# A change to a kernel

A Trainium2 kernel in raw Bass. Each change is traced through the code before it is run; then its result is given, and at the end why.

## The inputs

From the reference program:

~~~python
D_MODEL = 1024
BATCH = 1
SEQ = 256
DEPTH = 1
GRID_W = 64
CTX_LEN = 256
N_MIXERS = 4
N_MOD = 6
EPS = 1e-6
FFN_HIDDEN = -(-8 * D_MODEL // (3 * 256)) * 256
GLA_HEADS = 4
GLA_QK = D_MODEL // 2
GLA_VD = D_MODEL
GLA_DK = GLA_QK // GLA_HEADS
GLA_DV = GLA_VD // GLA_HEADS
GLA_RANK = 16
GLA_GATE_NORM = 16.0
GLA_CHUNK = 64
GLA_IN = 2 * GLA_QK + GLA_VD + D_MODEL + 2 * GLA_RANK
HY_SHORT = 3
HY_BANDS = 16
HY_EMB = 1 + 2 * HY_BANDS
HY_FILTER_DIM = 64
HY_DECAY_TARGET = 1e-2
HY_FAST_DECAY = 0.3
HY_SLOW_DECAY = 1.5
ML_HEADS = 4
ML_INNER = 2 * D_MODEL
ML_DH = ML_INNER // ML_HEADS
ML_BLOCK = 4
ML_NBLOCKS = ML_INNER // ML_BLOCK
ML_CONV = 3
ML_CHUNK = 64
S5_GROUP = 16
S5_GROUPS = D_MODEL // S5_GROUP
S5_STATE = 64
S5_DT_MIN = 1e-3
S5_DT_MAX = 1e-1
N_GLA = (DEPTH + 3) // N_MIXERS
N_HY = (DEPTH + 2) // N_MIXERS
N_ML = (DEPTH + 1) // N_MIXERS
N_S5 = DEPTH // N_MIXERS
CHUNK = 64
A_HEADS = 8
A_DK = 128
A_DV = 128
A_CONV = 4
A_W = A_HEADS * A_DV
B_HEADS = 16
def setup_inputs(seed=0):
    out = dict(first_inputs(seed))
    for name, value in second_inputs(seed + 1).items():
        if name != "x":
            out[name + "_2"] = value
    return out
def setup_inputs(seed=0):
    import zlib
    import numpy as np
    out = dict(_drawn_inputs(seed))
    spreads = {}
    factors = {'gla_norm_g': 5.529,
     'b_ada_2': 3.086,
     'b_gate_2': 8.0,
     'a_log_2': 5.908,
     'norm_a_2': 8.0,
     'rel_bias_2': 5.005,
     'ln1_b_2': 2.781,
     'b_conv_ffn_2': 7.932,
     'ln2_b_2': 2.849}
    for name, (base, spread) in spreads.items():
        noise = np.random.default_rng([zlib.crc32(name.encode()), seed]).standard_normal(out[name].shape)
        drawn = base * np.exp(spread * noise) if base else spread * noise
        out[name] = jnp.asarray(drawn.astype(out[name].dtype))
    for name, factor in factors.items():
        out[name] = (out[name] * factor).astype(out[name].dtype)
    return out
~~~

## The kernel

This version passes the check below. Parts that the changes do not touch are left out, as marked.

~~~python
from contextlib import ExitStack
import concourse.bass as bass
from concourse import mybir
import numpy as np
F32 = mybir.dt.float32
F32R = mybir.dt.float32r
I32 = mybir.dt.int32
ALU = mybir.AluOpType
ACT = mybir.ActivationFunctionType
AX_X = mybir.AxisListType.X
P = 128
D = 1024
KT = D // P
T = 256
CHUNK = 64
HALF = 1024
NCH = T // CHUNK
FFN = 2816
FT = FFN // P
GH, GDK, GDV = 4, 128, 256
DH, DDK = 8, 128
BH, BDH = 16, 64
REL = 320
EPS_RMS, EPS_LN = 1e-6, 1e-5
# ... lines 25 to 37 stand in the diff
    for layer, pattern, count in LAYERS:
        first[layer] = (count_of["S"], turn)
        for n in range(count):
            for kind in pattern:
                laid.append((kind, LAID[layer] + n if kind == "S" and layer in LAID else count_of[kind]))
                stream.append((kind, count_of[kind]))
                count_of[kind] += 1
        turn += {"gla_k": 2 * count, "gla_v": 2 * count, "mod_first": 0, "mods": 0, "ffn_out": 4, "ffn_out_rest": 0, "band_v": 2 * count,
                 "down": 4, "gates": count + BH // 4}.get(layer, count)
    return laid, first, stream
COLUMNS = [("c", 8), ("c_ctx", 8), ("mod_b", 48), ("norm_g", 32), ("gla_b_gate", 8), ("gla_norm_g", 2),
# ... lines 49 to 55 left out
N_SPLIT = sum(count * pattern.count("S") for _, pattern, count in LAYERS)
N_ROWS = 8
RELEASE = {"S": "parts_ready", "R": "row_product", "A": "accumulated"}
# ... lines 59 to 90 left out
def two_blocks(nc, panels, x, ctx_x, columns, c_rows, w_glr, w_gate, w_beta_a, head_rows, rel_bias, out):
    _, first, stream = plan_stream()
    place = {entry: n for n, entry in enumerate(stream)}
    with ExitStack() as ctx:
        def sb(name, shape, dt=F32, scope=ctx):
            return scope.enter_context(nc.sbuf_tensor(name, shape, dt))
        signals = {}
        def S(name):
            if name not in signals:
                signals[name] = ctx.enter_context(nc.semaphore(name))
            return signals[name]
        PB = ctx.enter_context(nc.psum_tensor("panel_banks", [P, TURNS, 512], F32))
        MB = ctx.enter_context(nc.psum_tensor("work_banks", [P, 4, 512], F32))
# ... lines 104 to 109 left out
        ones = sb("ones", [P, T])
# ... lines 111 to 125 left out
        dec = sb("g_decay", [P, 8, 4])
# ... lines 127 to 134 left out
        def col(name, i=0, n=1):
            return cols[:, COL[name] + i:COL[name] + i + n]
        with ExitStack() as scope:
            hhi = sb("act_hi", [P, 16, T], F32R, scope)
# ... lines 139 to 160 left out
        with ExitStack() as scope:
            take = arena("gla_work", WORK, scope)
            g_q = take(GH, T)
            g_k = take(GH, 2 * T)
            g_v = take(4, D)
            g_r = take(KT, T)
            g_x = take(8, 2 * T)
            g_a = take(GH, 4, T, at_=take.at[0] - 4096)
            e_at = take.at[0]
            g_q1 = take(8, T)
            g_k1 = take(8, T)
            resets = take(8 * T, at_=e_at + 2048)
            g_soft = take(8, 2 * T)
            g_k3 = take(8, T, at_=e_at + 4096)
            g_q3 = take(8, T, at_=e_at + 6144)
            s_at = take.at[0]
            g_q2 = take(2, GH, P)
            g_k2 = take(2, GH, P)
            g_o = take(GH, 2, T)
# ... lines 180 to 186 left out
            g_sq = take(GH, 2, T, at_=e_at + 2048)
            g_rs = take(GH, T, at_=e_at + 4096)
# ... lines 189 to 306 left out
        def _(pe):
# ... lines 308 to 314 left out
            def take_turn():
                t = turn[0]
                turn[0] += 1
                if t >= TURNS:
                    pe.wait_ge(S("panel_evacuated"), t - TURNS + 1)
                return t % TURNS
            def three_pass(out_, weights, moving, start, stop):
                (a_hi, a_lo), (b_hi, b_lo) = weights, moving
                for p, (a, b) in enumerate(((a_hi, b_hi), (a_hi, b_lo), (a_lo, b_hi))):
# ... lines 324 to 326 left out
            def quarter(j, h, m, b, x_unit, nf=1, ready=None):
                o = PB[:, b[m], :] if nf == 2 else PB[:, b[0], m * T:m * T + T]
                for k in range(4 * h, 4 * h + 4):
# ... lines 330 to 332 left out
                    ins = three_pass(o, tuple(w[:, w0:w0 + P] for w in parts_of(j, k)),
                                     tuple(v[:, x_unit(k):x_unit(k) + nf, :] for v in (hhi, hlo)),
# ... lines 335 to 343 left out
            def token_quarter(j, h, n, b, x_unit, tile):
                unit, t0 = tile
                for k in range(4 * h, 4 * h + 4):
                    ins = three_pass(PB[:, b, (n % 2) * 256:(n % 2) * 256 + 256],
                                     tuple(v[:, x_unit(k) + unit, t0:t0 + P] for v in (hhi, hlo)),
# ... lines 349 to 351 left out
            def token_panel(j, x_unit, tiles):
                b = [take_turn() for _ in range(len(tiles) // 2)]
                for h in range(2):
                    open_half(j, h)
                    for n, tile in enumerate(tiles):
                        ins = token_quarter(j, h, n, b[n // 2], x_unit, tile)
                    ins.then_inc(S("multiplied"), 1)
            def row_product(a):
                if a >= TURNS:
                    pe.wait_ge(S("rows_read"), a - TURNS + 1)
                for h in range(2):
                    u = 2 * place[("R", a)] + h
                    pe.wait_ge(S(f"landed{u % RAW}"), 16 * (u // RAW + 1))
                    for k in range(4):
                        ins = pe.matmul(PB[0:2, a % TURNS, 0:256], cact[:, 0:2, 4 * h + k],
# ... lines 367 to 380 left out
            for k in range(KT):
                if k % 4 == 0:
                    pe.wait_ge(S("input_squares"), k // 4 + 1)
                ins = pe.matmul(MB[:, 0, :], ones[:, 0:P], sq1[:, k, :], start=(k == 0), stop=(k == KT - 1))
# ... lines 385 to 396 left out
            pair = lambda k: 2 * k
            j = 0
            panel(j, pair, 2, "h1_lo")
            j += 1
            pe.wait_ge(S("gate_w_landed"), 32)
            pe.wait_ge(S("glr_ready"), 1)
            for i in range(8):
                if i >= 3:
                    pe.wait_ge(S("gate_biased"), i - 2)
                pe.matmul(MB[:, i % 3, :], wgp[:, i * P:i * P + P], glr, start=True, stop=True)\
                    .then_inc(S("gate_sum"), 1)
            panel(j, pair, 2)
            j += 1
# ... lines 410 to 465 stand in the diff
                    ins = pe.matmul(MB[:, bank, 0:T], ones[:, 0:P], src[:, k, :], start=(k == 0),
                                    stop=(k == KT - 1))
                if r == 3:
                    ins.then_inc(S(signal), 1)
            single = lambda k: k
            turn[0] = first["gla_out"][1]
            pe.wait_ge(S("gla_read"), 4)
            for n in range(4):
                panel(j, single, ready=None if n else "gla_lo")
                j += 1
                if n == 0:
                    pe.wait_ge(S("gla_factor"), 2)
# ... lines 478 to 487 left out
            def project_hidden(j, first_turn, name):
                turn[0] = first_turn
                banks = []
                for i in range(11):
                    for h in range(2):
# ... lines 493 to 495 left out
                        for m in range(KT):
                            if f == 0 and m % 2 == 0:
                                banks.append(take_turn())
                            ins = three_pass(PB[:, banks[m // 2], (m % 2) * T:(m % 2) * T + T],
# ... lines 500 to 509 left out
            for i in range(12):
                panel(j, single, ready=None if i else "h3_lo")
                j += 1
                if i:
                    continue
# ... lines 515 to 521 left out
            def qk_norm(part):
# ... lines 523 to 526 left out
                for b in range(4):
                    ins = pe.matmul(MB[:, b, :], ones[:, 0:P], sq3[:, part * 8 + 2 * b:part * 8 + 2 * b + 2, :],
# ... lines 529 to 557 left out
            for n, row in enumerate((2, 0, 3)):
# ... lines 559 to 563 left out
            for n, row in enumerate((2, 0)):
# ... lines 565 to 573 left out
            steps = [("A", None, s_u), ("N2", s_nt, s_n), ("N2T", s_n, s_nt), ("T2", s_n, None), ("N4", s_nt, s_n),
# ... lines 575 to 577 left out
            for t in range(2):
# ... lines 579 to 581 left out
                for h in range(DH):
                    for n, rhs in enumerate((qkv, kb)):
# ... lines 584 to 589 left out
                for p, (name, lhs, rhs) in enumerate(steps):
                    for sem, count in SOLVE_WAITS[p]:
                        pe.wait_ge(S(sem), count + t * SOLVE_COUNTS[sem])
                    bank = 2 * (p % 2)
# ... lines 594 to 655 left out
            pe.wait_ge(S("panel_evacuated"), first["gates"][1])
# ... lines 657 to 672 left out
            def band_out(h):
# ... lines 674 to 677 left out
                o = PB[r, out_bank[0], (h // 2 % 2) * T:(h // 2 % 2) * T + T]
# ... lines 679 to 719 left out
        def _(act):
            def exp_table():
                act.preload_act_table_set("natural_log_exp_and_others")
# ... lines 723 to 731 left out
            def then(ins):
                steps[0] += 1
                ins.then_inc(S("act_step"), 1)
                act.wait_ge(S("act_step"), steps[0])
            def upper_half(v):
                while done[0] <= min(v, 2 * N_SPLIT - 1):
                    v_, (j, h) = done[0], divmod(done[0], 2)
                    u = 2 * place[("S", j)] + h
                    act.wait_ge(S(f"landed{u % RAW}"), 16 * (u // RAW + 1))
                    if v_ >= PARTS:
                        act.wait_ge(S("multiplied"), v_ - PARTS + 1)
                    act.activation(whi[:, v_ % PARTS, :], raw[:, u % RAW, :], ACT.Copy)\
                        .then_inc(S("upper_ready"), 1)
                    done[0] += 1
            def upper_parts(j):
                upper_half(2 * j + 1)
            def product(j):
                upper_half(2 * j + 4)
                act.wait_ge(S("multiplied"), 2 * j + 2)
            def factor(out_, sums, n, which, name):
                then(act.activation(out_, sums, ACT.Ln, scale=1.0 / n, bias=eps[:, which:which + 1]))
                act.activation(out_, out_, ACT.Exp, scale=-0.5).then_inc(S(name), 1)
# ... lines 754 to 758 left out
            exp_table()
            act.wait_ge(S("x_landed"), 32)
            act.wait_ge(S("constants"), CONSTANTS)
            for k in (0, 4):
                act.activation(sq1[:, k:k + 4, 0:T], xt[:, k:k + 4], ACT.Square)
                act.activation(sq1[:, k:k + 4, T:2 * T], xc[:, k:k + 4], ACT.Square).then_inc(S("input_squares"), 1)
            for a in range(N_ROWS):
                if a == TURNS:
                    act.wait_ge(S("norm_sum"), 1)
                    factor(rs[:], MB[:, 0, :], D, 0, "norm_factor")
                act.wait_ge(S("row_product"), 2 * a + 2)
                act.activation(mod_rows[:, a, :], PB[0:2, a % TURNS, 0:256], ACT.Copy).then_inc(S("rows_read"), 1)
            upper_parts(0)
            def h1_upper(k):
                act.wait_ge(S("h1_ready"), k + 1)
                act.activation(hhi[:, 2 * k:2 * k + 2, :].rearrange("p a b -> p (a b)"), h1[:, k, :], ACT.Copy)\
# ... lines 775 to 783 left out
            h1_upper(KT - 1)
            widen_c(1)
            exp_table()
            upper_parts(1)
            turn = 0
            def bank():
                nonlocal turn
                turn += 1
# ... lines 792 to 814 stand in the diff
            act.activation(g_q1, g_q1, ACT.Exp, scale=1 / 16).then_inc(S("gate_exp"), 1)
# ... lines 816 to 854 stand in the diff
                    if bias is None:
                        ins = act.activation(hhi[:, base + k, :], src(k), ACT.Copy)
# ... lines 857 to 863 stand in the diff
                    f = 2 * r + m
                    ins = act.activation(y1[:, f, :], b[:, m * T:m * T + T], ACT.Identity, scale=scale[:, f:f + 1])
                ins.then_inc(S("panel_evacuated"), 1)
            act.wait_ge(S("gains_ready"), 1)
            for i in range(4):
                if i < 2:
                    product(j)
                act.wait_ge(S("multiplied"), 2 * j + 2)
                evacuate_scaled(bank(), i, gcol)
                if i < 3:
                    upper_parts(j + 2)
# ... lines 875 to 880 left out
            factor(rs[:, 0:T], MB[:, 0, 0:T], D, 0, "norm_factor")
            for r in range(4):
                act.wait_ge(S("x_new"), r + 1)
                act.activation(sq2[:, 2 * r:2 * r + 2, :], xt[:, 2 * r:2 * r + 2, :], ACT.Square)\
                    .then_inc(S("squares"), 1)
            upper_parts(j + 1)
            act.wait_ge(S("norm_sum"), 3)
            factor(rs[:, 0:T], MB[:, 0, 0:T], D, 0, "norm_factor")
            upper_tiles("h2_scaled", lambda k: h2[:, k, :], "h2_hi", bias=lambda k: modc[:, 24 + k, 0:1])
            widen_c(2)
            def hidden_upper(i, name):
                act.wait_ge(S(name), i + 1)
                act.activation(fhi[:, i, :], f_g[:, i % 2, :], ACT.Copy).then_inc(S("panel_evacuated"), 1)
            for i in range(22):
                product(j)
                act.activation(f_s[:, i % 2, :], bank()[:, 0:T], ACT.Silu).then_inc(S("hidden_silu"), 1)
                upper_parts(j + 2)
# ... lines 898 to 901 left out
            exp_table()
            for i in range(11):
                upper_parts(j + 2)
                j += 1
            act.wait_ge(S("multiplied"), 2 * j)
            banks = [bank() for _ in range(4)]
            for r in range(4):
                act.activation(sq2[:, 2 * r:2 * r + 2, :], pair(banks[r]), ACT.Square).then_inc(S("squares"), 1)
            act.wait_ge(S("gains_ready"), 2)
            for r in range(4):
# ... lines 912 to 915 left out
                ins.then_inc(S("panel_evacuated"), 1)
            act.wait_ge(S("norm_sum"), 4)
            factor(rs[:, 0:T], MB[:, 0, 0:T], D, 0, "norm_factor")
            upper_tiles("h3_ready", lambda k: h3[:, k, :], "h3_hi")
# ... lines 920 to 922 left out
            exp_table()
            then(act.activation(hm[:, 4, :], hm[:, 1, :], ACT.Abs))
            then(act.activation(hm[:, 4, :], hm[:, 4, :], ACT.Exp, scale=-1.0))
# ... lines 926 to 929 left out
            for i in range(12):
                product(j)
                b = bank()
                for m in range(2):
                    ins = act.activation(cy[:, i % 2, m, :], b[:, m * T:m * T + T], ACT.Identity,
                                         scale=col("conv_a_2", 72 + 2 * i + m))
                ins.then_inc(S("conv_begun"), 1)
                upper_parts(j + 2)
                act.wait_ge(S("conv_done"), i + 1)
                act.activation(qkv[:, 2 * i:2 * i + 2, :], cy[:, i % 2, :, :], ACT.Silu)\
                    .then_inc(S("panel_evacuated"), 1)
                j += 1
            for i in range(4):
                product(j)
                act.activation(zs[:, 2 * i:2 * i + 2, :], pair(bank()), ACT.Silu).then_inc(S("panel_evacuated"), 1)
                upper_parts(j + 2)
                if i < 2:
                    act.wait_ge(S("panel_evacuated"), first["z"][1])
                    act.activation(sq3[:, 8 * i:8 * i + 8, :], qkv[:, 8 * i:8 * i + 8, :], ACT.Square)\
# ... lines 949 to 951 left out
            def tend(step):
                while 2 * taken[0] + 2 <= tended(step):
                    g = taken[0]
                    upper_half(2 * j + g + PARTS)
                    if g % 2 and g < 24:
# ... lines 957 to 960 left out
                        act.activation(dst, pair(bank()), ACT.Copy, scale=BDH ** -0.5 if i < 4 else 1.0)\
                            .then_inc(S("panel_evacuated"), 1)
                    taken[0] += 1
            exp_table()
            all_banks = MB[:].rearrange("p a b -> p (a b)")
            act.wait_ge(S("qk_sums"), 1)
            factor(rs2, all_banks, 1, 0, "qk_factor")
# ... lines 968 to 970 left out
            factor(rs2, all_banks, 1, 0, "qk_factor")
# ... lines 972 to 988 left out
            for c in range(NCH):
# ... lines 990 to 994 left out
                act.activation(vn[rows, :], flat(MB[rows, 2:4, :]), ACT.Copy).then_inc(S("v_new"), 1)
# ... lines 996 to 998 left out
                act.activation(odq[:, :, cs], b, ACT.Square).then_inc(S("delta_squares"), 1)
                act.activation(od[:, :, cs], b, ACT.Copy).then_inc(S("panel_evacuated"), 1)
# ... lines 1001 to 1008 left out
            def evacuate_gates(i):
# ... lines 1010 to 1014 left out
                ins.then_inc(S("panel_evacuated"), 1)
# ... lines 1016 to 1021 left out
            for h in range(BH):
# ... lines 1023 to 1027 left out
                act.activation(bpt[:, h % 2, :], MB[:, 2 + h % 2, 0:384], ACT.Copy).then_inc(S("probs_turned"), 1)
# ... lines 1029 to 1032 left out
                if h % 4 == 3:
                    act.wait_ge(S("band_out"), h + 1)
                    act.activation(ob[:, 2 * g:2 * g + 2, :], pair(bank()), ACT.Copy).then_inc(S("panel_evacuated"), 1)
# ... lines 1036 to 1040 left out
            act.activation(flat(hhi[:, 8:16, :]), flat(od), ACT.Copy).then_inc(S("oa_hi"), 1)
# ... lines 1042 to 1044 left out
            act.wait_ge(S("panel_evacuated"), first["branch_a"][1])
            act.activation(ga, ga, ACT.Sigmoid).then_inc(S("gates_open"), 1)
            exp_table()
            act.activation(flat(hhi[:, 0:8, :]), flat(ob), ACT.Copy).then_inc(S("ob_hi"), 1)
# ... lines 1049 to 1052 left out
            for dst in (ya, yb):
                for i in range(4):
                    product(j)
                    act.activation(dst[:, 2 * i:2 * i + 2, :], pair(bank()), ACT.Copy)\
                        .then_inc(S("panel_evacuated"), 1)
# ... lines 1058 to 1064 left out
            for i in range(4):
# ... lines 1066 to 1071 left out
                ins.then_inc(S("panel_evacuated"), 1)
                upper_parts(j + 2)
                j += 1
            def layer_norm(count, name, dst, done_name):
                act.wait_ge(S("ln_sum"), count)
                act.activation(rs[:, 0:T], MB[:, 0, 0:T], ACT.Copy, scale=1.0 / D).then_inc(S("ln_mean"), 1)
                for r in range(4):
                    act.wait_ge(S("ln_centred"), 4 * count + r - 3)
                    act.activation(sq2[:, 2 * r:2 * r + 2, :], y3[:, 2 * r:2 * r + 2, :], ACT.Square)\
                        .then_inc(S("ln_squares"), 1)
                act.wait_ge(S("ln_var"), count)
                factor(rs[:, T:2 * T], MB[:, 1, 0:T], D, 1, "ln_factor")
                for k in range(KT):
                    act.wait_ge(S("ln_scaled"), 8 * (count - 1) + k + 1)
                    act.activation(dst[:, k, :], y3[:, k, :], ACT.Identity, bias=col(name, k))\
# ... lines 1087 to 1089 left out
            def h4_upper(k):
                act.wait_ge(S("h4_ready"), k + 1)
                act.activation(hhi[:, k, :], h2[:, k, :], ACT.Copy).then_inc(S("h4_hi"), 1)
# ... lines 1093 to 1095 left out
            for i in range(22):
                product(j)
                b = bank()
                for m in range(2):
                    ins = act.activation(f_u[:, i % 2, m, :], b[:, m * T:m * T + T], ACT.Identity,
                                         scale=col("conv_ffn_2", 88 + 22 * m + i),
                                         bias=col("b_conv_ffn_2", 22 * m + i))
                ins.then_inc(S("up_begun"), 1)
                upper_parts(j + 2)
# ... lines 1105 to 1110 left out
            exp_table()
            for i in range(11):
                upper_parts(j + 2)
                j += 1
            act.wait_ge(S("multiplied"), 2 * j)
            for r in range(4):
                b = bank()
# ... lines 1118 to 1121 left out
                ins.then_inc(S("panel_evacuated"), 1)
            layer_norm(2, "ln2_b_2", f_out, "out_ready")
        @block.vector
        def _(dve):
            done = [0]
            steps = [0]
            def then(ins):
                steps[0] += 1
                ins.then_inc(S("dve_step"), 1)
                dve.wait_ge(S("dve_step"), steps[0])
            def lower_half(v):
                while done[0] <= min(v, 2 * N_SPLIT - 1):
                    v_, (j, h) = done[0], divmod(done[0], 2)
                    u = 2 * place[("S", j)] + h
                    dve.wait_ge(S("upper_ready"), v_ + 1)
                    dve.tensor_tensor(wlo[:, v_ % PARTS, :], raw[:, u % RAW, :],
                                      whi[:, v_ % PARTS, :].bitcast(F32), ALU.subtract)\
                        .then_inc(S("parts_ready"), 1)
                    done[0] += 1
            def lower_parts(j):
                lower_half(2 * j + 1)
# ... lines 1143 to 1146 left out
            def over_tokens(v, n=T):
                return v.unsqueeze(2).to_broadcast([v.shape[0], v.shape[1], n])
            def over_tiles(v, n):
                return v.unsqueeze(1).to_broadcast([v.shape[0], n, v.shape[1]])
            fed = [0]
            def accumulate(count=1):
                for _ in range(count):
                    n = fed[0]
                    fed[0] += 1
                    if n in (0, 16):
                        dve.wait_ge(S("c_wide"), 1 + n // 16)
                    for h in range(2):
                        u = 2 * place[("A", n)] + h
                        dst = modc[:, 16 + 2 * n + h, 0:1] if n < 16 else mod2[:, 2 * n - 32 + h:2 * n - 31 + h]
                        dve.wait_ge(S(f"landed{u % RAW}"), 16 * (u // RAW + 1))
                        dve.tensor_tensor_reduce(raw[:, u % RAW, :], raw[:, u % RAW, :], cwide[:], 1.0, 0.0,
                                                 ALU.mult, ALU.add, dst).then_inc(S("accumulated"), 1)
# ... lines 1164 to 1166 left out
            lower_parts(0)
            dve.wait_ge(S("rows_turned"), 1)
            then(dve.tensor_tensor(modc[:, 0:16, :], MB[:, 1, 0:32].rearrange("p (a b) -> p a b", b=2),
                                   over_tokens(col("mod_b", 0, 16), 2), ALU.add))
            for s in range(2):
                ins = dve.scalar_tensor_tensor(sc_a[:, s, :], modc[:, 8:16, s], 1.0, col("norm_g", 0, 8),
                                               ALU.add, ALU.mult)
            then(ins)
            dve.wait_ge(S("norm_factor"), 1)
            def h1_lower(k):
                dve.wait_ge(S("h1_hi"), k + 1)
                lower(flat(hlo[:, 2 * k:2 * k + 2, :]), h1[:, k, :], flat(hhi[:, 2 * k:2 * k + 2, :]), "h1_lo")
            for k in range(KT):
                for s in range(2):
                    dve.scalar_tensor_tensor(h1[:, k, s * T:s * T + T], (xt[:], xc)[s][:, k, :],
                                             sc_a[:, s, k:k + 1], rs[:, s * T:s * T + T], ALU.mult, ALU.mult)\
                        .then_inc(S("h1_scaled"), 1)
                if k >= 2:
                    h1_lower(k - 2)
            h1_lower(6)
# ... lines 1187 to 1193 stand in the diff
                    .then_inc(S("gate_biased"), 1)
            lower_parts(2)
            dve.wait_ge(S("constants"), GLA_CONSTANTS)
            for d in range(2):
                dve.wait_ge(S("gate_soft"), d + 1)
                x4, e4 = flat(g_x[:, 4 * d:4 * d + 4, :]), flat(g_soft[:, 4 * d:4 * d + 4, :])
# ... lines 1200 to 1206 stand in the diff
                edge = lat[:, :, tile, P - 1 if d == 0 else 0]
                dve.tensor_tensor(g_q1[:, 4 * d:4 * d + 4, :].rearrange("p h (t c) -> p h t c", c=P), lat,
                                  lat[:, :, :, mid:mid + 1].to_broadcast([P, GH, 2, P]), ALU.subtract)
                of = dec[:, 4 * d:4 * d + 4, :]
                dve.tensor_copy(of[:, :, 0:2], lat[:, :, :, mid])
                dve.tensor_tensor(of[:, :, 2], lat[:, :, 1 - tile, mid], edge, ALU.subtract)
# ... lines 1213 to 1221 stand in the diff
            then(ins)
# ... lines 1223 to 1241 stand in the diff
                dve.tensor_tensor(g_q2[:, d], g_q1[:, 4 * d:4 * d + 4, qt:qt + P],
                                  of[:, :, 2:3].to_broadcast([P, GH, P]), ALU.mult)
# ... lines 1244 to 1255 stand in the diff
                diag = g_a[:, :, b, b * P:b * P + P]
# ... lines 1257 to 1276 stand in the diff
                if bias is None:
                    ins = dve.tensor_tensor(lo, src, hi, ALU.subtract)
                else:
                    ins = dve.scalar_tensor_tensor(lo, src, bias, hi, ALU.add, ALU.subtract)
                ins.then_inc(S(name + "_lo"), 1)
            def staggered(make, split, behind=2, n=KT):
                for k in range(n + behind):
                    if k < n:
                        make(k)
# ... lines 1286 to 1294 stand in the diff
                if i < 3:
                    lower_parts(j + 2)
                j += 1
            def group(v, r):
                return v[:, 2 * r:2 * r + 2, :]
            def add_normed(r):
                dve.wait_ge(S("dve_step"), steps[0])
                dve.tensor_tensor(group(xt, r), group(xt, r), group(y1, r), ALU.add).then_inc(S("x_new"), 1)
# ... lines 1303 to 1308 left out
            then(dve.scalar_tensor_tensor(sc_a[:, 0, :], modc[:, 32:40, 0], 1.0, col("norm_g", 16, 8),
                                          ALU.add, ALU.mult))
            dve.wait_ge(S("panel_evacuated"), 22)
# ... lines 1312 to 1314 left out
            lower_parts(j + 1)
            dve.wait_ge(S("x_new"), 4)
            dve.wait_ge(S("norm_factor"), 3)
            staggered(lambda k: dve.scalar_tensor_tensor(h2[:, k, :], xt[:, k, :], sc_a[:, 0, k:k + 1],
                                                         rs[:, 0:T], ALU.mult, ALU.mult)
                      .then_inc(S("h2_scaled"), 1),
                      lambda k: lower_tile(k, h2[:, k, :], "h2", bias=modc[:, 24 + k, 0:1]))
            def hidden_lower(i, evacuated, name):
                dve.wait_ge(S("panel_evacuated"), evacuated + i + 1)
                lower(flo[:, i, :], f_g[:, i % 2, :], fhi[:, i, :], name)
            t0 = first["ffn_in"][1]
            accumulate()
            for i in range(22):
                if i >= 2:
                    dve.wait_ge(S("hidden_lo"), i - 1)
                accumulate()
                lower_half(2 * j + 4)
                dve.wait_ge(S("hidden_silu"), i + 1)
                dve.tensor_tensor(f_g[:, i % 2, :], f_s[:, i % 2, :], PB[:, (t0 + i) % TURNS, T:2 * T], ALU.mult)\
                    .then_inc(S("hidden_gated"), 1)
                lower_parts(j + 2)
# ... lines 1336 to 1339 left out
            for i in range(11):
                if i < 1:
                    accumulate()
                lower_parts(j + 2)
                j += 1
                if i == 1:
                    dve.wait_ge(S("accumulated"), 80)
                    then(dve.tensor_tensor(modc[:, 40:48, 0], modc[:, 40:48, 0], col("mod_b", 40, 8), ALU.add))
                    dve.tensor_tensor(gcol[:], modc[:, 40:48, 0], col("norm_g", 24, 8), ALU.mult)\
                        .then_inc(S("gains_ready"), 1)
                    then(dve.tensor_tensor(mod2[:], mod2[:], col("b_ada_2", 0, 48), ALU.add))
                    then(dve.tensor_scalar(sc_a[:, 1, :], mod2[:, 8:16], 1.0, None, ALU.add))
            dve.wait_ge(S("panel_evacuated"), first["qkv"][1])
# ... lines 1353 to 1359 left out
            staggered(make_h3, lambda k: lower_tile(k, h3[:, k, :], "h3"), behind=1)
# ... lines 1361 to 1364 left out
            then(dve.scalar_tensor_tensor(hm[:, 6, :], hm[:, 1, :], 0.0, hm[:, 4, :], ALU.max, ALU.add))
            then(dve.tensor_scalar(hm[:, 1, :], hm[:, 6, :], hrow[:, 0:1], -1.0, ALU.mult, ALU.mult))
            for c in range(NCH):
                cs = slice(c * CHUNK, c * CHUNK + CHUNK)
                ins = dve.tensor_tensor_scan(hm[:, 2, cs], ones[0:DH, 0:CHUNK], hm[:, 1, cs], 0.0,
                                             ALU.mult, ALU.add)
            then(ins)
            rows = hm[:, 2, :].rearrange("p (c t) -> p c t", t=CHUNK)
            dve.tensor_tensor(hm[:, 5, :].rearrange("p (c t) -> p c t", t=CHUNK),
                              rows[:, :, CHUNK - 1:CHUNK].to_broadcast([DH, NCH, CHUNK]), rows, ALU.subtract)\
# ... lines 1375 to 1377 left out
            for i in range(12):
                lower_half(2 * j + 4)
                dve.wait_ge(S("conv_begun"), i + 1)
                b = PB[:, (t0 + i) % TURNS, :]
                for s in range(1, 4):
                    for m in range(2):
                        o = cy[:, i % 2, m, s:T]
                        ins = dve.scalar_tensor_tensor(o, b[:, m * T:m * T + T - s],
                                                       col("conv_a_2", 24 * (3 - s) + 2 * i + m), o,
                                                       ALU.mult, ALU.add)
                    if s < 3:
                        then(ins)
                ins.then_inc(S("conv_done"), 1)
                lower_parts(j + 2)
                j += 1
            for i in range(4):
                lower_parts(j + 2)
                j += 1
            taken = [0]
            def tend(step):
                while 2 * taken[0] + 2 <= tended(step):
                    lower_half(2 * j + taken[0] + PARTS)
# ... lines 1400 to 1462 left out
            for c in range(NCH):
# ... lines 1464 to 1484 left out
                dve.wait_ge(S("panel_evacuated"), first["band_v"][1] + 2 * c + 2)
# ... lines 1486 to 1524 left out
            def merge(i):
                dve.wait_ge(S("panel_evacuated"), first["branch_b"][1] + i + 1)
                then(dve.tensor_tensor(group(yb, i), group(yb, i), ga[:, 8 + 2 * i:10 + 2 * i, :], ALU.mult))
                dve.tensor_tensor(group(ya, i), group(ya, i), group(yb, i), ALU.add).then_inc(S("merged"), 1)
            def residual(turn, r):
                dve.wait_ge(S("panel_evacuated"), turn + r + 1)
# ... lines 1531 to 1541 left out
            dve.wait_ge(S("panel_evacuated"), first["branch_b"][1])
# ... lines 1543 to 1614 left out
def _lay_out(inputs):
# ... lines 1616 to 1627 left out
    gla, w2 = a["gla_w_in"][0], a["w_in_2"][0]
# ... lines 1629 to 1663 left out
~~~

## The check

Each version is built for the chip and then run in the instruction-level simulator with its race detector on. The run must end, and the outputs must be finite and agree with the reference within bounds. A version can fail by a data race, a semaphore race, a deadlock, NaN or inf, wrong values, a read of memory that it has not written, or a refusal by the build. The simulator fills memory that was never written with NaN and refuses most reads of bytes that still belong to an earlier tile. The race detector takes semaphore waits and drains, with what follows from them, as order. Queue order serves between TensorE's matmuls and transposes, except in the row-tile case below; on another engine it does not order a compute instruction's write after an earlier compute instruction's read, whatever the distance. It also counts as data races, when nothing orders them, two engines on one PSUM bank and 32-partition quadrant, reads included; two matmuls from different row tiles of one tiling mode into one bank and quadrant; and two Pool instructions in which different Q7 cores both read or both write the same 16 partitions, the cores being counted from each operand's start partition. A wait on an engine's compute instruction covers its earlier compute instructions. Most reads of SBUF or PSUM bytes last written under another tensor's name are refused, padding included.

## Change 1, to the kernel above

~~~diff
--- before.py
+++ after.py
@@ -25,13 +25,13 @@
 ALPHA = 2.0 ** 0.25
 NEG = -1e30
 RAW, PARTS, TURNS = 6, 4, 4
-LAYERS = [("mod_first", "R", 8), ("gla_k", "S", 2), ("gla_q", "S", 2), ("gla_r", "S", 2), ("gla_r_rest", "SA", 2),
-          ("gla_v", "SAA", 4), ("mods", "A", 2), ("gla_out", "SA", 4), ("ffn_in", "SA", 22),
+LAYERS = [("mod_first", "R", 8), ("gla_k", "S", 2), ("gla_q", "S", 2), ("gla_r", "S", 4),
+          ("gla_v", "SAA", 4), ("mods", "A", 4), ("gla_out", "SA", 4), ("ffn_in", "SA", 22),
           ("ffn_out", "SA", 2), ("ffn_out_rest", "S", 9), ("qkv", "S", 12), ("z", "S", 4),
           ("band_q", "S", 4), ("band_k", "S", 4), ("band_v", "S", 4), ("gates", "S", 8),
           ("branch_a", "S", 4), ("branch_b", "S", 4), ("mix", "S", 4), ("up", "S", 22),
           ("down", "S", 11)]
-LAID = {"gla_k": 0, "gla_v": 2, "gla_q": 6, "gla_r": 8, "gla_r_rest": 10}
+LAID = {"gla_k": 0, "gla_v": 2, "gla_q": 6, "gla_r": 8}
 def plan_stream():
     laid, first, stream, count_of = [], {}, [], {"S": 0, "R": 0, "A": 0}
     turn = 0
@@ -410,56 +410,68 @@
             for _ in range(6):
                 panel(j, pair)
                 j += 1
-            for i in range(4):
-                if i == 3:
-                    pe.wait_ge(S("gate_biased"), 8)
-                    pe.wait_ge(S("ctx_keys"), 1)
+            def ctx_scores():
+                pe.wait_ge(S("gate_biased"), 8)
+                pe.wait_ge(S("ctx_keys"), 1)
+                for h in range(GH):
+                    for t in range(2):
+                        for d in range(2):
+                            ins = pe.matmul(MB[:, h, t * T:t * T + T], g_k3[:, 4 * d + h, t * P:t * P + P],
+                                            g_q3[:, 4 * d + h, :], start=(d == 0), stop=(d == 1))
+                    ins.then_inc(S("ctx_scores"), 1)
+            def lat_scores():
+                pe.wait_ge(S("lat_keys"), 1)
+                for h in range(GH):
+                    pe.wait_ge(S("ctx_weights"), h + 1)
+                    for n, (key, query) in enumerate(((g_k1[:, h, 0:P], g_q1[:, h, 0:P]), (g_k2[:, 0, h, :], g_q2[:, 0, h, :]),
+                                                      (g_k2[:, 1, h, :], g_q2[:, 1, h, :]),
+                                                      (g_k1[:, 4 + h, P:T], g_q1[:, 4 + h, P:T]))):
+                        ins = pe.matmul(MB[:, h, n * P:n * P + P], key, query, start=True, stop=True)
+                    ins.then_inc(S("lat_scores"), 1)
+            def other_scores():
+                for b, i0, t in ((0, 4, 0), (1, 0, 1)):
+                    pe.wait_ge(S("lat_weights"), b + 1)
                     for h in range(GH):
-                        for t in range(2):
-                            for d in range(2):
-                                ins = pe.matmul(MB[:, h, t * T:t * T + T], g_k3[:, 4 * d + h, t * P:t * P + P],
-                                                g_q3[:, 4 * d + h, :], start=(d == 0), stop=(d == 1))
-                        ins.then_inc(S("ctx_scores"), 1)
-                token_panel(j, pair, [(0, 0), (0, P), (1, 0), (1, P)])
-                j += 1
-            pe.wait_ge(S("lat_keys"), 1)
-            for h in range(GH):
-                pe.wait_ge(S("ctx_weights"), h + 1)
-                for n, (key, query) in enumerate(((g_k1[:, h, 0:P], g_q1[:, h, 0:P]), (g_k2[:, 0, h, :], g_q2[:, 0, h, :]),
-                                                  (g_k2[:, 1, h, :], g_q2[:, 1, h, :]),
-                                                  (g_k1[:, 4 + h, P:T], g_q1[:, 4 + h, P:T]))):
-                    ins = pe.matmul(MB[:, h, n * P:n * P + P], key, query, start=True, stop=True)
-                ins.then_inc(S("lat_scores"), 1)
-            def values(h, tiles, last):
+                        ins = pe.matmul(MB[:, b, h * P:h * P + P], g_k1[:, i0 + h, t * P:t * P + P],
+                                        g_q1[:, i0 + h, t * P:t * P + P], start=True, stop=True)
+                    ins.then_inc(S("other_scores"), 1)
+            def values(h):
+                pe.wait_ge(S("panel_evacuated"), 12 + 2 * h)
                 for v in range(2):
-                    for n in tiles:
-                        ins = pe.matmul(PB[:, h, v * T:v * T + T], g_v[:, n, h * GDV + v * P:h * GDV + v * P + P],
+                    for n in (2, 3, 0, 1):
+                        ins = pe.matmul(MB[:, (h + 2) % 4, v * T:v * T + T],
+                                        g_v[:, n, h * GDV + v * P:h * GDV + v * P + P],
                                         g_a[:, h, n, :], start=(n == 2 and v == 0), stop=(n == 1),
                                         skip_group_check=True)
-                if last:
-                    ins.then_inc(S("gla_done"), 1)
-            pe.wait_ge(S("panel_evacuated"), 18)
-            for h in (0, 1):
-                values(h, (2, 3), False)
-            for b, i0, t in ((0, 4, 0), (1, 0, 1)):
-                pe.wait_ge(S("lat_weights"), b + 1)
-                for h in range(GH):
-                    ins = pe.matmul(MB[:, b, h * P:h * P + P], g_k1[:, i0 + h, t * P:t * P + P],
-                                    g_q1[:, i0 + h, t * P:t * P + P], start=True, stop=True)
-                ins.then_inc(S("other_scores"), 1)
-            for h in (2, 3):
-                values(h, (2, 3), False)
-            pe.wait_ge(S("lat_weights"), GH)
-            pe.wait_ge(S("weights_ready"), 2)
-            for h in range(GH):
-                values(h, (0, 1), True)
-            for h in range(GH):
+                ins.then_inc(S("gla_done"), 1)
+            def gla_norm(h):
                 pe.wait_ge(S("gla_squares"), h + 1)
                 for v in range(2):
-                    ins = pe.matmul(MB[:, 2 + h // 2, (h % 2) * T:(h % 2) * T + T], ones[:, 0:P], g_sq[:, h, v, :],
+                    ins = pe.matmul(PB[:, h // 2, (h % 2) * T:(h % 2) * T + T], ones[:, 0:P], g_sq[:, h, v, :],
                                     start=(v == 0), stop=(v == 1))
                 if h % 2:
                     ins.then_inc(S("gla_norm_sum"), 1)
+            for i in range(4):
+                if i == 0:
+                    ctx_scores()
+                elif i == 1:
+                    lat_scores()
+                elif i == 2:
+                    other_scores()
+                else:
+                    pe.wait_ge(S("lat_weights"), GH)
+                    pe.wait_ge(S("weights_ready"), 2)
+                    values(0)
+                    values(1)
+                token_panel(j, pair, [(0, 0), (0, P), (1, 0), (1, P)])
+                j += 1
+            values(2)
+            pe.wait_ge(S("panel_evacuated"), 18)
+            gla_norm(0)
+            gla_norm(1)
+            values(3)
+            gla_norm(2)
+            gla_norm(3)
             def norm_part(name, count, r, src, bank=0, signal="norm_sum"):
                 pe.wait_ge(S(name), count + r + 1)
                 for k in (2 * r, 2 * r + 1):
@@ -792,23 +804,19 @@
                 return PB[:, (turn - 1) % TURNS, :]
             def pair(b):
                 return b.rearrange("p (a b) -> p a b", a=2)
-            j = 0
-            for i in range(2):
-                product(j)
+            def evacuate_keys(i):
                 for m in range(2):
                     act.activation(g_k[:, 2 * i + m, :], bank(), ACT.Copy).then_inc(S("panel_evacuated"), 1)
-                upper_parts(j + 2)
-                j += 1
-                x4, e4 = (v[:, 4 * i:4 * i + 4, :] for v in (g_x, g_soft))
-                act.wait_ge(S("gate_biased"), 4 * i + 4)
+            product(0)
+            evacuate_keys(0)
+            upper_parts(2)
+            for d in range(2):
+                x4, e4 = (v[:, 4 * d:4 * d + 4, :] for v in (g_x, g_soft))
+                act.wait_ge(S("gate_biased"), 4 * d + 4)
                 then(act.activation(e4, x4, ACT.Abs))
                 then(act.activation(e4, e4, ACT.Exp, scale=-1.0))
                 act.activation(e4, e4, ACT.Ln, bias=eps[:, 2:3]).then_inc(S("gate_soft"), 1)
-            for i in range(2):
-                product(j)
-                act.activation(g_q[:, 2 * i:2 * i + 2, :], pair(bank()), ACT.Copy).then_inc(S("panel_evacuated"), 1)
-                upper_parts(j + 2)
-                j += 1
+            upper_half(6)
             act.wait_ge(S("cumulated"), 1)
             act.activation(g_k1, g_q1, ACT.Exp, scale=-1 / 16).then_inc(S("gate_exp"), 1)
             act.activation(dec[:], dec[:], ACT.Exp, scale=1 / 16)
@@ -816,39 +824,51 @@
             for i in range(8):
                 ins = act.activation(g_k3[:, i, :], g_x[:, i, T:2 * T], ACT.Exp, scale=-1 / 16, bias=ends[:, i:i + 1])
             ins.then_inc(S("gate_exp"), 1)
+            product(1)
+            evacuate_keys(1)
+            upper_parts(3)
+            j = 2
+            for i in range(2):
+                product(j)
+                act.activation(g_q[:, 2 * i:2 * i + 2, :], pair(bank()), ACT.Copy).then_inc(S("panel_evacuated"), 1)
+                upper_parts(j + 2)
+                j += 1
             for i in range(4):
                 product(j)
                 act.activation(g_r[:, 2 * i:2 * i + 2, :], pair(bank()), ACT.Silu).then_inc(S("panel_evacuated"), 1)
                 upper_parts(j + 2)
                 j += 1
+            def square_head(h):
+                act.wait_ge(S("gla_done"), h + 1)
+                act.activation(g_sq[:, h].rearrange("p a b -> p (a b)"), MB[:, (h + 2) % 4, :], ACT.Square)\
+                    .then_inc(S("gla_squares"), 1)
+            def gla_factor(n):
+                act.wait_ge(S("gla_norm_sum"), n + 1)
+                factor(g_rs[:, 2 * n:2 * n + 2, :].rearrange("p a b -> p (a b)"), PB[:, n, :], GDV, 0, "gla_factor")
+            for h in range(GH):
+                act.wait_ge(S("ctx_scores"), h + 1)
+                act.activation(g_a[:, h, 2:4, :], pair(MB[:, h, :]), ACT.Copy).then_inc(S("ctx_weights"), 1)
             for i in range(4):
-                if i < 3:
+                if i < 2:
                     product(j)
                 act.wait_ge(S("multiplied"), 2 * j + 2)
                 for m in range(2):
                     act.activation(g_v[:, 2 * m:2 * m + 2, i * GDV:i * GDV + GDV], pair(bank()), ACT.Copy)\
                         .then_inc(S("panel_evacuated"), 1)
-                if i == 3:
-                    continue
-                upper_parts(j + 2)
-                j += 1
+                if i < 2:
+                    upper_parts(j + 2)
+                j += 1
+                if i == 0:
+                    for h in range(GH):
+                        act.wait_ge(S("lat_scores"), h + 1)
+                        act.activation(g_a[:, h, 0:2, :], pair(MB[:, h, :]), ACT.Copy).then_inc(S("lat_weights"), 1)
                 if i == 2:
-                    for h in range(GH):
-                        act.wait_ge(S("ctx_scores"), h + 1)
-                        act.activation(g_a[:, h, 2:4, :], pair(MB[:, h, :]), ACT.Copy).then_inc(S("ctx_weights"), 1)
-            j += 1
-            exp_table()
-            for h in range(GH):
-                act.wait_ge(S("lat_scores"), h + 1)
-                act.activation(g_a[:, h, 0:2, :], pair(MB[:, h, :]), ACT.Copy).then_inc(S("lat_weights"), 1)
-            for h in range(GH):
-                act.wait_ge(S("gla_done"), h + 1)
-                act.activation(g_sq[:, h].rearrange("p a b -> p (a b)"), PB[:, h, :], ACT.Square)\
-                    .then_inc(S("gla_squares"), 1)
-            upper_parts(13)
-            for n in range(2):
-                act.wait_ge(S("gla_norm_sum"), n + 1)
-                factor(g_rs[:, 2 * n:2 * n + 2, :].rearrange("p a b -> p (a b)"), MB[:, 2 + n, :], GDV, 0, "gla_factor")
+                    exp_table()
+                    square_head(0)
+                    square_head(1)
+            square_head(2)
+            gla_factor(0)
+            upper_parts(12)
             def upper_tiles(name, src, done_name, base=0, ready=0, bias=None):
                 for k in range(KT):
                     act.wait_ge(S(name), ready + k + 1)
@@ -857,7 +877,13 @@
                     else:
                         ins = act.activation(hhi[:, base + k, :], src(k), ACT.Identity, bias=bias(k))
                     ins.then_inc(S(done_name), 1)
-            upper_tiles("gla_gated", lambda k: g_o[:, k // 2, k % 2, :], "gla_hi")
+            for k in range(KT):
+                if k == 4:
+                    square_head(3)
+                    gla_factor(1)
+                act.wait_ge(S("gla_gated"), k + 1)
+                act.activation(hhi[:, k, :], g_o[:, k // 2, k % 2, :], ACT.Copy).then_inc(S("gla_hi"), 1)
+            upper_parts(13)
             def evacuate_scaled(b, r, scale):
                 act.activation(sq2[:, 2 * r:2 * r + 2, :], pair(b), ACT.Square).then_inc(S("squares"), 1)
                 for m in range(2):
@@ -1187,7 +1213,7 @@
             h1_lower(7)
             dve.wait_ge(S("glr_sum"), 1)
             dve.tensor_copy(glr, MB[0:32, 0, :]).then_inc(S("glr_ready"), 1)
-            lower_parts(1)
+            lower_half(4)
             for i in range(8):
                 dve.wait_ge(S("gate_sum"), i + 1)
                 dve.tensor_scalar(g_x[:, i, :], MB[:, i % 3, :], col("gla_b_gate", i), None, ALU.add)\
@@ -1200,7 +1226,7 @@
                 then(dve.scalar_tensor_tensor(x4, x4, 0.0, e4, ALU.min, ALU.subtract))
                 x4 = x4 if d == 0 else x4[:, ::-1]
                 then(dve.tensor_tensor_scan(x4, resets, x4, 0.0, ALU.mult, ALU.add))
-                lower_parts(3 + d)
+            lower_half(6)
             for d in range(2):
                 lat = g_x[:, 4 * d:4 * d + 4, 0:T].rearrange("p h (t c) -> p h t c", c=P)
                 mid, tile, end = (63, 0, T - 1) if d == 0 else (64, 1, 0)
@@ -1213,9 +1239,16 @@
                 dve.tensor_tensor(of[:, :, 3], edge, lat[:, :, tile, mid], ALU.subtract)
                 ins = dve.tensor_scalar(ends[:, 4 * d:4 * d + 4], g_x[:, 4 * d:4 * d + 4, T + end], 1 / 16, None, ALU.mult)
             ins.then_inc(S("cumulated"), 1)
+            lower_parts(3)
+            dve.wait_ge(S("panel_evacuated"), 4)
+            dve.wait_ge(S("gate_exp"), 3)
+            for d in range(2):
+                k1, k3 = g_k1[:, 4 * d:4 * d + 4, :], g_k3[:, 4 * d:4 * d + 4, :]
+                dve.tensor_tensor(k3, k3, g_k[:, :, T:2 * T], ALU.mult)
+                ins = dve.tensor_tensor(k1, k1, g_k[:, :, 0:T], ALU.mult)
+            then(ins)
             lower_parts(5)
             dve.wait_ge(S("panel_evacuated"), first["gla_r"][1])
-            dve.wait_ge(S("gate_exp"), 2)
             for d in range(2):
                 q4 = g_q1[:, 4 * d:4 * d + 4, :]
                 ins = dve.scalar_tensor_tensor(flat(q4), flat(q4), GDK ** -0.5, flat(g_q), ALU.mult, ALU.mult)
@@ -1223,19 +1256,9 @@
             lower_parts(6)
             for d in range(2):
                 q4, q3 = (v[:, 4 * d:4 * d + 4, :].rearrange("p h (t c) -> p h t c", c=P) for v in (g_q1, g_q3))
-                dve.tensor_tensor(q3, q4, dec[:, 4 * d:4 * d + 4, 0:2].unsqueeze(3).to_broadcast([P, GH, 2, P]), ALU.mult)
-            dve.wait_ge(S("gate_exp"), 3)
-            for d in range(2):
-                k3 = g_k3[:, 4 * d:4 * d + 4, :]
-                ins = dve.tensor_tensor(k3, k3, g_k[:, :, T:2 * T], ALU.mult)
+                ins = dve.tensor_tensor(q3, q4, dec[:, 4 * d:4 * d + 4, 0:2].unsqueeze(3).to_broadcast([P, GH, 2, P]), ALU.mult)
             ins.then_inc(S("ctx_keys"), 1)
             lower_parts(7)
-            for d in range(2):
-                k1 = g_k1[:, 4 * d:4 * d + 4, :]
-                ins = dve.tensor_tensor(k1, k1, g_k[:, :, 0:T], ALU.mult)
-            then(ins)
-            accumulate()
-            lower_parts(8)
             for d in range(2):
                 qt, kt = (T - P, 0) if d == 0 else (0, T - P)
                 of = dec[:, 4 * d:4 * d + 4, :]
@@ -1244,12 +1267,10 @@
                 ins = dve.tensor_tensor(g_k2[:, d], g_k1[:, 4 * d:4 * d + 4, kt:kt + P],
                                         of[:, :, 3:4].to_broadcast([P, GH, P]), ALU.mult)
             ins.then_inc(S("lat_keys"), 1)
-            accumulate()
-            lower_parts(9)
-            for i in range(4):
+            lower_parts(8)
+            for i in range(3):
                 accumulate(2)
-                if i < 2:
-                    lower_parts(10 + i)
+                lower_parts(9 + i)
             dve.wait_ge(S("lat_weights"), GH)
             for b, mask in ((0, above), (1, below)):
                 dve.wait_ge(S("other_scores"), b + 1)
@@ -1257,20 +1278,20 @@
                 then(dve.copy_predicated(diag, over_tiles(mask.bitcast(I32), GH),
                                          MB[:, b, :].rearrange("p (a b) -> p a b", a=GH)))
                 dve.tensor_tensor(diag, diag, over_tiles(twice_diag[:], GH), ALU.mult).then_inc(S("weights_ready"), 1)
-            accumulate(2)
+            accumulate(3)
+            def gate_head(h):
+                dve.wait_ge(S("gla_done"), h + 1)
+                for v in range(2):
+                    ins = dve.scalar_tensor_tensor(g_o[:, h, v, :], MB[:, (h + 2) % 4, v * T:v * T + T],
+                                                   col("gla_norm_g", v), g_r[:, 2 * h + v, :], ALU.mult, ALU.mult)
+                ins.then_inc(S("gla_read"), 1)
+            gate_head(0)
+            gate_head(1)
+            accumulate(3)
             dve.wait_ge(S("accumulated"), 24)
             then(dve.tensor_tensor(modc[:, 16:40, 0], modc[:, 16:40, 0], col("mod_b", 16, 24), ALU.add))
-            for h in range(GH):
-                dve.wait_ge(S("gla_squares"), h + 1)
-                for v in range(2):
-                    ins = dve.scalar_tensor_tensor(g_o[:, h, v, :], PB[:, h, v * T:v * T + T],
-                                                   col("gla_norm_g", v), g_r[:, 2 * h + v, :], ALU.mult, ALU.mult)
-                ins.then_inc(S("gla_read"), 1)
-            dve.wait_ge(S("gla_read"), 4)
             dve.tensor_tensor(gcol[:], modc[:, 16:24, 0], col("norm_g", 8, 8), ALU.mult)\
                 .then_inc(S("gains_ready"), 1)
-            lower_parts(13)
-            dve.wait_ge(S("gla_factor"), 2)
             def lower_tile(k, src, name, base=0, bias=None):
                 dve.wait_ge(S(name + "_hi"), k + 1)
                 hi, lo = hhi[:, base + k, :].bitcast(F32), hlo[:, base + k, :]
@@ -1286,9 +1307,17 @@
                     if k >= behind:
                         split(k - behind)
             g_ot = lambda k: g_o[:, k // 2, k % 2, :]
-            staggered(lambda k: dve.tensor_tensor(g_ot(k), g_ot(k), g_rs[:, k // 2, :], ALU.mult)
-                      .then_inc(S("gla_gated"), 1),
-                      lambda k: lower_tile(k, g_ot(k), "gla"))
+            for n in range(2):
+                gate_head(n + 2)
+                dve.wait_ge(S("gla_read"), 2 * n + 2)
+                dve.wait_ge(S("gla_factor"), n + 1)
+                for k in range(4 * n, 4 * n + 4):
+                    dve.tensor_tensor(g_ot(k), g_ot(k), g_rs[:, k // 2, :], ALU.mult).then_inc(S("gla_gated"), 1)
+                if n == 0:
+                    lower_parts(12)
+                for k in range(4 * n, 4 * n + 4):
+                    lower_tile(k, g_ot(k), "gla")
+            lower_parts(13)
             j = 12
             for i in range(4):
                 accumulate()
~~~

### Trace

1. Hunks in order.
- `LAYERS`/`LAID`: `gla_r` and `gla_r_rest` merge into four S panels. `mods` goes from 2 to 4 A entries. This affects the stream order, the raw ring and `landed*`.
- PE: ctx, lat and other scores move before token panels 8, 9 and 10. `values` now writes `MB[:, (h+2)%4]` instead of `PB[:, h]`. The norm sums go to `PB[:, 0:2]`.
- ACT start: `evacuate_keys(1)` moves behind the gate exponentials.
- ACT middle: `square_head` reads MB and `gla_factor` reads PB. `ctx_weights` and `lat_weights` copies come earlier.
- ACT `gla_hi` loop: head 3 is squared at k == 4.
- DVE: `lower_half(4)` and `lower_half(6)` replace full lowers. The k1/k3 products come earlier, and the wait is `gate_exp` 3.
- DVE: the accumulate schedule changes to 2+2+2, 3, 3. `gate_head` waits `gla_done`. The final gating runs in two halves with `gla_factor` n+1.

2. Accumulate count: before `gla_out` the stream holds 8 (`gla_v`) + 4 (`mods`) = 12 A entries. DVE runs 3·2 + 3 + 3 = 12. Two increments each give 24, matching `wait_ge(S("accumulated"), 24)`. Turns: k 4, q 2, r 4, v 8, so `first["gla_r"][1]` = 6 and `gla_out` starts at 18. Closed.

3. Can the early reordering deadlock? PE panel 0 needs parts 0 and 1, lowered at `lower_parts(0)`. ACT `product(0)` makes upper half 4 once `multiplied` is 1, and DVE `lower_half(4)` waits for `upper_ready` 5. Upper half 6 waits `multiplied` 3, which is panel 1 half 0. That panel uses parts 2 and 3, lowered inside `lower_half(4)`. ACT makes half 6 before `wait_ge(S("cumulated"), 1)`, and DVE lowers it before incrementing `cumulated`. DVE `lower_parts(3)` then waits for half 7, made by ACT after `product(1)`. No cycle.

4. Middle trips: places are S0..S7 at 8..15, S8 at 16, A0 and A1 at 17 and 18, S9 at 19. ACT `product(7)` makes upper half 18, u = 38, whose slot previously held u = 32 (S8). DVE `lower_parts(8)` releases it and needs only halves 16 and 17, both made after `product(6)`. `product(9)` makes half 22, u = 50, previously u = 44 (S10), freed by DVE `lower_parts(10)`. That needs half 21, made by ACT at i = 0. The A units between them (46..49) need A2 and A3 accumulated, which DVE does first at i = 1. Closed.

5. S12 is at place 32, u = 64 and 65, previously A9 (58 and 59). A9 is accumulated in the second `accumulate(3)`, after `gate_head(1)`, which needs only `gla_done` 2. PE gives that before panel 11. ACT reaches `upper_parts(12)` after `gla_factor(0)`, and the `gla_squares` 2 and `panel_evacuated` 18 it depends on are both reachable. No cycle.

6. Early k products: `k3` and `k1` read `g_k`, evacuated at counts 1..4. DVE waits `panel_evacuated` 4 and `gate_exp` 3, the latter covering the exponentials of k1, q1, dec and k3. Then `then(ins)` waits. `ctx_keys` follows both q3 products. `g_k2` reads `g_k1` after that `then`. Closed.

7. Arena overlaps: by the printed offsets `g_a` covers `g_x`, `g_sq` covers `g_k1`, and `g_rs` covers the first part of `g_k3`. ACT writes `g_a` after `ctx_scores`, which follows `ctx_keys`, which follows `gate_exp` 3, the last read of `g_x`. `g_sq` is written after `gla_done`, and `other_scores`, the last PE reader of `g_k1`, precedes it on PE. `g_rs` is written after `gla_norm_sum`, later than PE `ctx_scores`. Closed.

8. PE banks: ctx scores fill MB 0..3 and each lat score waits `ctx_weights` h+1. `other_scores` overwrites MB 0 and 1 after `lat_weights` 1 and 2. `values(0)` and `values(1)` write MB 2 and 3 after `lat_weights` 4, while `values(2)` and `values(3)` write MB 0 and 1 after `weights_ready` 2, so DVE's predicated copies have finished. `g_v` for head h needs evacuation 12+2h, and ACT i = h brings exactly 12+2h. In each bank only the first matmul has `start`, so the v = 1 columns find cleared bits and overwrite; the accumulation is sound.

9. Norm sums: PE waits `panel_evacuated` 18 before writing PB 0 and 1, so all token banks are read. Values 14 to 18 are reachable, as ACT evacuates panel 11 before `square_head(2)`. Closed.

10. Who reads the output bank of `values(h)`? ACT: `act.wait_ge(S("gla_done"), h + 1)` then `act.activation(g_sq[:, h]..., MB[:, (h + 2) % 4, :], ACT.Square)`. DVE: `dve.wait_ge(S("gla_done"), h + 1)` then `dve.scalar_tensor_tensor(g_o[:, h, v, :], MB[:, (h + 2) % 4, v * T:v * T + T], ...)`. For h = 0 both read bank MB 2, all 128 partitions. The removed DVE block waited `gla_squares` h+1, which placed its read behind ACT's.

11. Does another chain order them for h = 0? Between `weights_ready` and `gate_head(0)` DVE runs `accumulate(3)`, whose waits are on landed DMAs. The `c_wide` wait happens only at n = 0 and 16. Those units (A6..A8, u = 52..57) depend on ring releases by DVE and on S parts, not on ACT's square. ACT before `square_head(0)` waits `multiplied` 22 and `gla_done` 1, neither of which needs DVE's `gla_read`. `gla_squares` is waited on only by PE `gla_norm`, and `gate_head(0)` waits on nothing after that. So nothing orders the two reads. Head 1 is the same on MB 3.

12. Does that count although both are reads? The Trainium skill's PSUM page says ScalarE and VectorE reading one bank and quadrant at once collide, reads against reads included, and the check counts them too. The fault is real.

13. Heads 2 and 3: for head 2, DVE waits `gla_done` 3 and ACT also waits `gla_done` 3, in banks MB 0. `gla_factor` 1 is waited on after `gate_head(2)`, so it orders nothing here. Head 3 (MB 1): again only `gla_done` 4 on both sides.

14. Final gating: `gla_read` 2 and 4 cover heads 0-1 and 0-3, and `gla_factor` 1 and 2 cover the matching halves of `g_rs`. ACT reaches k == 4 after `gla_gated` 4, which does not need head 3. No further fault here.

15. Weighing: ring, counts, overlaps and accumulation groups all close, and no deadlock precedes the fault. The missing order between `square_head(h)` and `gate_head(h)` holds on every schedule for each of the four heads. Forecast: the race detector reports a PSUM bank conflict between the ACT and DVE reads of the `values` banks, met first at head 0 or 1.

Verdict before the run: it fails with a data race (chance of passing: 4 in 100).

### Result

The version failed with a data race.

~~~text
PsumBankConflict: PSUM bank conflict (core 0): Activation READ(work_banks) and the earlier DVE READ(work_banks) both use PSUM bank 6, partitions 0-31, and nothing orders them: the earlier instruction is DVE instruction #128 and engine Activation is only synchronized with DVE instructions through #114.
Prior Instruction I-10777 : DVE TensorScalarPtr out=[dt.float32@gla_work_set+23808:[[25600, 128], [1, 256]]] in=[dt.float32@work_banks_set+1280:[[2048, 128], [1, 256]], dt.float32@columns_set+105:[[475, 128], [1, 1]], dt.float32@gla_work_set+7424:[[25600, 128], [1, 256]]] op0=AluOpType.mult reverse0=False op1=AluOpType.mult reverse1=False apply_transpose=False is_tensor_scalar_addr=False is_scalar_tensor_tensor=True is_tensor_tensor_scan=False negate_second_output=False  update:S[gla_read]++1
Current Instruction I-9066 : ACT Activation wait:S[gla_done]>=1 out=[dt.float32@gla_work_set+15360:[[25600, 128], [1, 512]]] in=[dt.float32@work_banks_set+1024:[[2048, 128], [1, 512]], 0, 1, 0] func=ActivationFunctionType.Square  update:S[gla_squares]++1
~~~

## Trying a fix

Steps 10 to 13 of the trace found this fault. The message's Activation read is `square_head(0)`, waiting `gla_done` 1; DVE instruction #128 is `gate_head(0)` at v = 1, with ACT synchronized only through #114. `gate_head` must wait `gla_squares`, which orders all four heads.

~~~diff
--- before.py
+++ after.py
@@ -1281,5 +1281,5 @@
             accumulate(3)
             def gate_head(h):
-                dve.wait_ge(S("gla_done"), h + 1)
+                dve.wait_ge(S("gla_squares"), h + 1)
                 for v in range(2):
                     ins = dve.scalar_tensor_tensor(g_o[:, h, v, :], MB[:, (h + 2) % 4, v * T:v * T + T],
~~~

Each square waits `gla_done` h+1, so waiting `gla_squares` h+1 orders DVE behind both the matmuls and ACT's read. The new risk is a cycle. Squares 0 and 1 need nothing from `gate_head`; square 2 precedes `upper_parts(12)`, whose ring slots need the second `accumulate(3)`; square 3 needs `gla_gated` 4, made before `gate_head(3)`. No cycle shows. A second fault in left-out lines or hidden behind this stop remains possible. Chance of passing: 88 in 100.

The patched version passed the check.

The pass confirms that the new wait orders both readers in all four heads and closes no cycle in the simulator; the patched version was not run on a chip. It cures the fault and keeps every part of the change. Given up is only the freedom of `gate_head(h)` to read before its head's square is finished. The reverse order, `square_head(h)` waiting on `gla_read` h+1, would also separate the reads, but was not run.

## Why change 1 failed

The rule comes from the message and the stated check, and the Trainium skill's PUSM page, titled PSUM — Partial Sum Buffer, agrees: ScalarE and VectorE must not read one bank and quadrant at once. Before change 1, DVE waited `gla_squares` h+1 before reading `PB[:, h]`. A chip would be harmed if the reads overlap: that page measures collision errors and wrong data. No run here was on a chip.

The trace in hindsight. The forecast was right. Steps 10 and 11 decided it, and both hold. Recounted: 12 A entries giving 24 increments, turns 10 before `gla_v` and 18 before `gla_out`, u = 38, 50 and 64, and `multiplied` 22 before `square_head(0)`. The message confirms head 0 and says nothing of heads 1 to 3, though the same code left them unordered. The patched version supports the closures on ring order, arena overlap and accumulation groups in the simulator, with no deadlock found. Step 4 has one slip that does not change its result: half 16 is made at the start of `product(6)`, and only half 17 after it. Steps 3 and 4 lean on the left-out body of `panel` for when its halves are signalled, and step 7 leans on the left-out body of `arena` for the offsets.

To carry over. When accesses to PSUM are moved or rescheduled, check that any two engines on one bank and quadrant are ordered by completion, directly or through a chain of waits. That both wait on the producer is not enough, since two reads of one PSUM bank and quadrant also collide.
